# A change to a kernel

A Trainium2 kernel in Tile for eight cores. Each change is traced through the code before it is run; then its result is given, and at the end why.

## The inputs

From the reference program:

~~~python
D_MODEL = 1024
BATCH = 1
SEQ = 256
DEPTH = 1
HGRN_HEADS = 8
HGRN_DK = D_MODEL // HGRN_HEADS
HGRN_DV = D_MODEL // HGRN_HEADS
HGRN_CHUNK = 64
MOBA_HEADS = 8
MOBA_HD = D_MODEL // MOBA_HEADS
MOBA_BLOCK = 256
MOBA_TOPK = 3
MOBA_QCHUNK = 16
ROPE_THETA = 10000.0
D_FF = ((8 * D_MODEL + 3 * 256 - 1) // (3 * 256)) * 256
N_PROJ = 2 * HGRN_HEADS * HGRN_DK + 2 * HGRN_HEADS * HGRN_DV + 3 * MOBA_HEADS * MOBA_HD + 2 * D_MODEL
DN_ALPHA = (2.0 * DEPTH) ** 0.25
DN_BETA = (8.0 * DEPTH) ** -0.25
LN_EPS = 1e-5
RMS_EPS = 1e-6
kernel_name = 'hybrid_hgrn2_moba_deepnorm'
_drawn_inputs = setup_float32
def setup_float32(seed: int = 0) -> dict:
    key = jax.random.key(0)
    ks = jax.random.split(key, 16)
    def nrm(k, shape, scale):
        return jax.random.normal(k, shape, jnp.float32) * scale
    d_a = HGRN_HEADS * HGRN_DV
    d_b = MOBA_HEADS * MOBA_HD
    return {
        'x': nrm(ks[0], (BATCH, SEQ, D_MODEL), 1.0),
        'w_in': nrm(ks[1], (DEPTH, D_MODEL, N_PROJ), D_MODEL ** -0.5),
        'lb_logits': nrm(ks[2], (DEPTH + 1, HGRN_HEADS * HGRN_DK), 0.1),
        'hgrn_norm_w': 1.0 + nrm(ks[3], (DEPTH, d_a), 0.02),
        'w_branch_a': nrm(ks[4], (DEPTH, d_a, D_MODEL), d_a ** -0.5),
        'w_branch_b': nrm(ks[5], (DEPTH, d_b, D_MODEL), d_b ** -0.5),
        'b_gate': nrm(ks[6], (DEPTH, 2 * D_MODEL), 0.1),
        'w_out': nrm(ks[7], (DEPTH, D_MODEL, D_MODEL), D_MODEL ** -0.5 * DN_BETA),
        'ln1_w': 1.0 + nrm(ks[8], (DEPTH, D_MODEL), 0.02),
        'ln1_b': nrm(ks[9], (DEPTH, D_MODEL), 0.02),
        'w_ffn_in': nrm(ks[10], (DEPTH, D_MODEL, 2 * D_FF), D_MODEL ** -0.5),
        'w_ffn_down': nrm(ks[11], (DEPTH, D_FF, D_MODEL), D_FF ** -0.5 * DN_BETA),
        'ln2_w': 1.0 + nrm(ks[12], (DEPTH, D_MODEL), 0.02),
        'ln2_b': nrm(ks[13], (DEPTH, D_MODEL), 0.02),
    }
def setup_float32(seed=0):
    import zlib
    import numpy as np
    out = dict(_drawn_inputs(seed))
    spreads = {}
    factors = {'lb_logits': 8.0,
     'hgrn_norm_w': 24.97,
     'b_gate': 7.994,
     'ln1_w': 2.88,
     'ln1_b': 2.726,
     'ln2_w': 24.012,
     'ln2_b': 22.881,
     'w_branch_b': 3.19}
    for name, (base, spread) in spreads.items():
        noise = np.random.default_rng([zlib.crc32(name.encode()), seed]).standard_normal(out[name].shape)
        drawn = base * np.exp(spread * noise) if base else spread * noise
        out[name] = jnp.asarray(drawn.astype(out[name].dtype))
    for name, factor in factors.items():
        out[name] = (out[name] * factor).astype(out[name].dtype)
    return out
def setup_inputs():
    return {k: jnp.asarray(v).astype(jnp.bfloat16) for k, v in setup_float32(0).items()}
~~~

## The kernel

This version passes the check below.

~~~python
import numpy as np
import ml_dtypes
import concourse.bass as bass
import concourse.tile as tile
from concourse import mybir
from concourse.replica_groups import get_hbm_peer
BF = mybir.dt.bfloat16
F32 = mybir.dt.float32
A = mybir.AluOpType
AF = mybir.ActivationFunctionType
AX8 = ("core_a", "core_b", "hbm")
GROUP = [list(range(8))]
D = 1024
S = 256
NK = 8
FF = 2816
FC = FF // 8
ALPHA = 2.0 ** 0.25
LN_EPS = 1e-5
RMS_EPS = 1e-6
SCALE = 128 ** -0.5
LB_MIN = 5e-5
def input_shard_spec():
    return {
        "lb_logits": (None, AX8),
        "hgrn_norm_w": (None, AX8),
        "w_branch_a": (None, None, AX8),
        "w_branch_b": (None, None, AX8),
        "w_out": (None, None, AX8),
        "w_ffn_down": (None, AX8, None),
    }
def _rope_tables():
    half = 64
    inv = 10000.0 ** (-np.arange(half, dtype=np.float64) / half)
    ang = np.arange(S, dtype=np.float64)[None, :] * inv[:, None]
    c, s = np.cos(ang), np.sin(ang)
    t = np.concatenate([np.concatenate([c, c], 0), np.concatenate([-s, s], 0)], 1) * 128 ** -0.25
    return t.astype(ml_dtypes.bfloat16)
def _block_ones():
    i = np.arange(128) // 8
    return (i[:, None] == i[None, :]).astype(np.float32) / 1024
def kernel(tc: tile.TileContext, ins: dict, outs: list) -> None:
    nc = tc.nc
    V, SC, P, T, SY = nc.vector, nc.scalar, nc.gpsimd, nc.tensor, nc.sync
    out = outs[0]
    rope_d = nc.inline_tensor(_rope_tables(), name="rope_tab")
    bo_d = nc.inline_tensor(_block_ones(), name="blk_ones")
    with tc.sbuf_pool(name="sb", bufs=1) as sb, tc.psum_pool(name="ps", bufs=7) as pp, \
            tc.psum_pool(name="wp", bufs=1) as wpool:
        def tl(shape, dt, name):
            return sb.tile(shape, dt, name=name)
        def ps(name, dt=F32):
            n = 512 if dt == F32 else 1024
            return pp.tile([128, n], dt, name=name, tag="ps")
        xn = tl([128, 2, D], BF, "xn")
        xsrc = ins["x"][0].rearrange("(a p) d -> p a d", p=128)
        vrow = tl([32, 128], BF, "vrow")
        lrow = tl([2, 128], BF, "lrow")
        wz = tl([128, 512], BF, "wz")
        V.memset(vrow[:], 0.0)
        V.memset(wz[:], 0.0)
        SY.dma_start(out=lrow[:], in_=ins["lb_logits"][:, :])
        for a in range(2):
            SC.dma_start(out=xn[:, a, :], in_=xsrc[:, a, :])
        pid = SY.partition_id()
        pid_p = P.partition_id()
        wr = ins["w_in"][0].rearrange("(k p) n -> p k n", p=128)
        G_HQ, G_HF, G_HI, G_HG, G_MQ, G_MK, G_MV, G_GA, G_GB = range(9)
        wt = {}
        pair, odd = (pid >> 1).with_bounds(max_val=3), pid & 1
        def load_group(g):
            t = tl([128, NK, 128], BF, f"w{g}")
            SY.dma_start(out=t[:], in_=wr[:, :, bass.ds(pid * 128 + g * 1024, 128)])
            wt[g] = t
        def load_pair(g0, g1):
            t = tl([128, NK, 256], BF, f"w{g0}")
            SY.dma_start(out=t[:], in_=wr[:, :, bass.ds(pair * 256 + odd * ((g1 - g0) * 1024) + g0 * 1024, 256)])
            wt[g0] = t
        load_group(G_HF)
        load_group(G_HQ)
        rope = tl([128, 2, S], BF, "rope")
        load_pair(G_MQ, G_MK)
        load_pair(G_HI, G_MV)
        SY.dma_start(out=rope[:], in_=rope_d[:, :].rearrange("p (c t) -> p c t", c=2))
        load_group(G_HG)
        SY.dma_start(out=vrow[0:8, :], in_=ins["ln1_w"][0].rearrange("(r c) -> r c", c=128))
        SY.dma_start(out=vrow[8:16, :], in_=ins["ln1_b"][0].rearrange("(r c) -> r c", c=128))
        SY.dma_start(out=vrow[16:17, :], in_=ins["hgrn_norm_w"][:, :])
        SY.dma_start(out=vrow[17:19, :],
                     in_=ins["b_gate"][0, bass.ds(pair * 256 + odd * 1024, 256)].rearrange("(a n) -> a n", a=2))
        SY.dma_start(out=vrow[21:22, :], in_=ins["ln1_w"][:, bass.ds(pid * 128, 128)])
        SY.dma_start(out=vrow[22:23, :], in_=ins["ln1_b"][:, bass.ds(pid * 128, 128)])
        load_pair(G_GA, G_GB)
        wb = {}
        def load_w(nm, gate):
            t = tl([128, NK, 128], BF, nm + "_t")
            if gate:
                gate(t[0:1, 0, 0:1])
            SY.dma_start(out=t[:], in_=ins[nm][0].rearrange("(p k) n -> p k n", k=NK))
            wb[nm] = t
        def v_gate(ap):
            V.memset(ap, 0.0)
        def load_branch():
            load_w("w_branch_a", v_gate)
            load_w("w_branch_b", v_gate)
        def load_out():
            load_w("w_out", lambda ap: SC.activation(ap, wz[0:1, 0:1], AF.Copy))
        wfi = tl([128, NK, 2, FC], BF, "wfi")
        wfd = tl([128, 3, D], BF, "wfd")
        bo = tl([128, 128], F32, "bo")
        lnv = tl([128, 4, 128], BF, "lnv")
        wfsrc = ins["w_ffn_in"][0].rearrange("(k p) n -> p k n", p=128)
        def load_wfi(k, n, eng=V):
            if eng is V:
                V.memset(wfi[0:1, k:k + n, 0, 0:1], 0.0)
            else:
                SC.activation(wfi[0:1, k:k + n, 0, 0:1], wz[0:1, 0:n].unsqueeze(2), AF.Copy)
            for i in range(k, k + n):
                SY.dma_start(out=wfi[:, i], in_=wfsrc[:, i, :].rearrange("p (j f) -> p j f", j=2)
                             [:, :, bass.ds(pid * FC, FC)])
        def load_wfd():
            V.memset(wfd[0:1, 0, 0:1], 0.0)
            SY.dma_start(out=wfd[:, 0:2, :], in_=ins["w_ffn_down"][0, 0:256].rearrange("(k p) n -> p k n", p=128))
            V.memset(wfd[0:1, 2, 0:1], 0.0)
            SY.dma_start(out=wfd[0:96, 2, :], in_=ins["w_ffn_down"][0, 256:352])
        def load_tail():
            V.memset(bo[0:1, 0:1], 0.0)
            SY.dma_start(out=bo[:], in_=bo_d[:, :])
            for i, nm in enumerate(("ln1_w", "ln1_b", "ln2_w", "ln2_b")):
                v = ins[nm][0].rearrange("(j c) -> j c", c=128)
                V.memset(lnv[0:1, i, 0:1], 0.0)
                SY.dma_start(out=lnv[:, i, :], in_=v.unsqueeze(0).broadcast_to([16, 8, 128]))
        ident = tl([128, 128], BF, "ident")
        P.memset(ident[:], 1.0)
        P.affine_select(out=ident[:], in_=ident[:], compare_op=A.is_equal, fill=0.0, base=0,
                        pattern=[[-1, 128]], channel_multiplier=1)
        mneg = tl([128, 128], BF, "mneg")
        P.memset(mneg[:], 0.0)
        P.affine_select(out=mneg[:], in_=mneg[:], compare_op=A.is_ge, fill=-30000.0, base=0,
                        pattern=[[-1, 128]], channel_multiplier=1)
        m01 = tl([128, 128], BF, "m01")
        P.memset(m01[:], 1.0)
        P.affine_select(out=m01[:], in_=m01[:], compare_op=A.is_ge, fill=0.0, base=0,
                        pattern=[[1, 128]], channel_multiplier=-1)
        zrow = wz[0:1, 0:128]
        cst = tl([128, 8], F32, "cst")
        P.memset(cst[:, 0:1], 0.0)
        P.memset(cst[:, 1:2], LN_EPS)
        P.memset(cst[:, 2:3], -0.5)
        P.memset(cst[:, 3:4], RMS_EPS)
        P.memset(cst[:, 4:5], 40.0)
        eps3 = tl([128, 3], F32, "eps3")
        P.memset(eps3[:], 0.0)
        P.memset(eps3[:, 1:2], LN_EPS * 128)
        H = range(2)
        yaA = [tl([128, NK, 128], BF, f"yaA{h}") for h in H]
        ybA = [tl([128, NK, 128], BF, f"ybA{h}") for h in H]
        gA = [tl([128, NK, 128], BF, f"gA{h}") for h in H]
        rA = [tl([128, NK, 128], BF, f"rA{h}") for h in H]
        stA = [tl([128, NK, 3], F32, f"stA{h}") for h in H]
        rO = [tl([128, 128], BF, f"rO{h}") for h in H]
        pA = [tl([128, NK, 128], BF, f"pA{h}") for h in H]
        oA = [tl([128, D], BF, f"oA{h}") for h in H]
        QK, HV, GG = [tl([128, 2, S], BF, n) for n in ("QK", "HV", "GG")]
        shared = [t[:] for l in ((QK, HV, GG), yaA, ybA, gA, rA, stA, rO, pA, oA) for t in l]
        with tc.collective(replica_groups=GROUP, shared_outs=shared, sems=21) as cc:
            sems = list(cc.sems)
            def bcast(i, dst, src, **kw):
                inc = cc.remote_dma_broadcast_einops(dst, src, remote_sem=sems[i], local_sem=sems[20], **kw)
                cc.wait_inc(sems[20], nc.gpsimd.remote_dma_broadcast_local_sem_inc, acquire_for_writing=[src])
                cc.wait_inc(sems[i], inc, acquire=[dst])
            ET = mybir.EngineType
            def swap(i, dst, src):
                for arm in tc.SwitchCoreId([ET.Pool], n=128):
                    e = arm.logical % 2
                    peer = get_hbm_peer(arm.pa)
                    to = ((0x00ff, 1 - e, peer.peer_routing_id, peer.peer_pid),
                          (0xff00, e, arm.pa.rid, arm.pa.pnc))
                    cc.remote_dma_fused(
                        [bass.RemoteDMATransfer(
                            dma_engine_mask=m, srcs=[bass.Src(src[:, a, :])],
                            dsts=[bass.Dst(dst[:, e, :], rid=rid, pnc=pnc, write_sem=sems[i].sem)])
                            for m, a, rid, pnc in to], local_sem=sems[20])
                    cc.wait_inc(sems[20], 16, acquire_for_writing=[src[:]])
                cc.wait_inc(sems[i], 16, acquire=[dst[:]])
            man = tc.manual_schedule(engines={ET.PE, ET.Activation, ET.DVE, ET.Pool})
            man.__enter__()
            SC.preload_act_table_set("natural_log_exp_and_others")
            wps = wpool.tile([128, 512], F32, name="wps")
            def warm(n):
                for _ in range(n):
                    T.matmul(wps[:, 0:512], wz[:, 0:128], wz[:], start=True, stop=True)
            warm(6)
            xT = tl([128, NK, S], BF, "xT")
            for a in range(2):
                for q in range(2):
                    pt = ps(f"xt{a}{q}", BF)
                    for i in range(4):
                        k = 4 * q + i
                        T.transpose(pt[:, 128 * i:128 * (i + 1)], xn[:, a, 128 * k:128 * (k + 1)], ident[:])
                    dst = xT[:, 4 * q:4 * q + 4, 128 * a:128 * (a + 1)]
                    src = pt[:, 0:512].rearrange("p (k t) -> p k t", k=4)
                    if q == 0:
                        V.tensor_copy(dst, src)
                    else:
                        SC.activation(dst, src, AF.Copy)
            def projT(g, name, a=0):
                p = ps(name)
                for k in range(NK):
                    T.matmul(p[:, 0:S], wt[g][:, k, 128 * a:128 * (a + 1)], xT[:, k, :],
                             start=(k == 0), stop=(k == NK - 1))
                return p
            def projN(g, name, n=128):
                p = ps(name)
                for h in H:
                    for k in range(NK):
                        T.matmul(p[:, n * h:n * (h + 1)], xT[:, k, 128 * h:128 * (h + 1)], wt[g][:, k, :],
                                 start=(k == 0), stop=(k == NK - 1))
                return p
            pl = ps("pl", BF)
            T.transpose(pl[:, 0:2], lrow[:], ident[0:2, 0:2])
            lcol = tl([128, 2], F32, "lcol")
            V.tensor_copy(lcol[:], pl[:, 0:2])
            lt = tl([128, 8], F32, "lt")
            LD, LE, LP, LB, LBF, L1M = [slice(i, i + 1) for i in range(6)]
            V.tensor_tensor(lt[:, LD], lcol[:, 1:2], lcol[:, 0:1], A.subtract)
            V.tensor_scalar(lt[:, LD], lt[:, LD], 40.0, -40.0, A.min, A.max)
            SC.activation(lt[:, LE], lt[:, LD], AF.Exp)
            SC.activation(lt[:, LP], lt[:, LE], AF.Ln, bias=1.0)
            SC.activation(lt[:, LB], lt[:, LP], AF.Exp, scale=-1.0)
            p_hf = projT(G_HF, "p_hf")
            zc = tl([128, S], F32, "zc")
            V.tensor_scalar(zc[:], p_hf[:, 0:S], -40.0, None, A.max)
            V.tensor_scalar(lt[:, LBF], lt[:, LB], LB_MIN, None, A.max)
            V.tensor_tensor(lt[:, L1M], lt[:, LD], lt[:, LP], A.subtract)
            Ez = tl([128, S], F32, "Ez")
            SC.activation(Ez[:], zc[:], AF.Exp, scale=-1.0)
            l2 = tl([128, S], F32, "l2")
            SC.activation(l2[:], Ez[:], AF.Ln, scale=lt[:, LBF], bias=1.0)
            l1 = tl([128, S], F32, "l1")
            SC.activation(l1[:], Ez[:], AF.Ln, bias=1.0)
            warm(2)
            p_hq = projT(G_HQ, "p_hq")
            warm(2)
            qc = tl([128, S], F32, "qc")
            V.tensor_scalar(qc[:], p_hq[:, 0:S], -40.0, None, A.max)
            Eq = tl([128, S], F32, "Eq")
            SC.activation(Eq[:], qc[:], AF.Exp, scale=-1.0)
            G = tl([128, S], F32, "G")
            V.tensor_tensor_scan(G[:], l2[:], l1[:], 0.0, A.add, A.subtract)
            w1 = tl([128, S], F32, "w1")
            P.tensor_tensor(w1[:], zc[:], l1[:], A.add)
            lq = tl([128, S], F32, "lq")
            SC.activation(lq[:], Eq[:], AF.Ln, bias=1.0)
            Gv = G[:].rearrange("p (b s) -> p b s", s=16)
            aC = tl([128, S], F32, "aC")
            aCv = aC[:].rearrange("p (b s) -> p b s", s=16)
            V.tensor_tensor(aCv, Gv, Gv[:, :, 7:8].broadcast_to([128, 16, 16]), A.subtract)
            Mc = Gv[:, :, 7]
            ca = tl([128, 56], F32, "ca")
            M2 = Mc.rearrange("p (m u) -> p m u", u=2)
            M4 = Mc.rearrange("p (m u) -> p m u", u=4)
            M8 = Mc.rearrange("p (m u) -> p m u", u=8)
            c4 = lambda o: ca[:, o:o + 8].rearrange("p (m u) -> p m u", u=2)
            c8 = lambda o: ca[:, o:o + 8].rearrange("p (m u) -> p m u", u=4)
            kg = tl([128, S], F32, "kg")
            V.tensor_tensor(kg[:], w1[:], aC[:], A.add)
            aq = tl([128, S], F32, "aq")
            V.tensor_tensor(aq[:], aC[:], lq[:], A.subtract)
            P.tensor_tensor(ca[:, 0:8], M2[:, :, 1], M2[:, :, 0], A.subtract)
            P.tensor_tensor(c8(32), M8[:, :, 4:8], M8[:, :, 3:4].broadcast_to([128, 2, 4]), A.subtract)
            P.tensor_tensor(ca[:, 40:48], Mc[:, 7:8].broadcast_to([128, 8]), Mc[:, 0:8], A.subtract)
            P.tensor_tensor(ca[:, 48:56], Mc[:, 8:16], Mc[:, 7:8].broadcast_to([128, 8]), A.subtract)
            V.tensor_tensor(c4(8), M4[:, :, 1:2].broadcast_to([128, 4, 2]), M4[:, :, 0:2], A.subtract)
            V.tensor_tensor(c4(16), M4[:, :, 2:4], M4[:, :, 1:2].broadcast_to([128, 4, 2]), A.subtract)
            V.tensor_tensor(c8(24), M8[:, :, 3:4].broadcast_to([128, 2, 4]), M8[:, :, 0:4], A.subtract)
            qkr = tl([128, 2, S], BF, "qkr")
            p_qk = [projT(G_MQ, f"p_qk{a}", a) for a in range(2)]
            sw = tl([128, 2, S], BF, "sw")
            t0, t1 = [tl([128, 2, S], BF, f"qk_{i}") for i in range(2)]
            def rope_swap(a):
                p = p_qk[a][:, 0:S]
                SC.activation(sw[64:128, a, :], p[0:64, :], AF.Copy)
                SC.activation(sw[0:64, a, :], p[64:128, :], AF.Copy)
            def rope_t0(a):
                V.tensor_tensor(t0[:, a, :], p_qk[a][:, 0:S], rope[:, 0, :], A.mult)
            def rope_t1(a):
                V.tensor_tensor(t1[:, a, :], sw[:, a, :], rope[:, 1, :], A.mult)
            def rope_add(a):
                V.tensor_tensor(qkr[:, a, :], t0[:, a, :], t1[:, a, :], A.add)
            rope_swap(0)
            KC = tl([128, S], BF, "KC")
            SC.activation(KC[:], kg[:], AF.Exp, scale=-1.0, bias=lt[:, L1M])
            cf = tl([128, 56], F32, "cf")
            SC.activation(cf[:], ca[:], AF.Exp)
            eq = tl([128, S], F32, "eq")
            SC.activation(eq[:], aq[:], AF.Exp)
            rope_t0(0)
            rope_t0(1)
            rope_swap(1)
            rope_t1(0)
            QC = tl([128, S], BF, "QC")
            V.tensor_tensor(QC[:], p_hq[:, 0:S], eq[:], A.mult)
            rope_add(0)
            rope_t1(1)
            KB = tl([128, 8, 2, 16], BF, "KB")
            KC2 = KC[:].rearrange("p (m u s) -> p m u s", u=2, s=16)
            V.tensor_copy(KB[:, :, 1, :], KC2[:, :, 1, :])
            rope_add(1)
            load_branch()
            def lvl(src, b, first, off, name, eng=V):
                n = 128 // b
                u = b // 16
                t = tl([128, n, u, 16], BF, name)
                sv = src[:].rearrange("p (m w u s) -> p m w u s", w=2, u=u, s=16)
                eng.tensor_tensor(t[:], sv[:, :, 0 if first else 1],
                                  cf[:, off:off + n * u].rearrange("p (m u) -> p m u", u=u)
                                  .unsqueeze(3).broadcast_to([128, n, u, 16]), A.mult)
                return t[:].rearrange("p m u s -> p (m u s)")
            K64 = lvl(KC, 64, True, 24, "K64", P)
            K32 = lvl(KC, 32, True, 8, "K32", P)
            K128 = lvl(KC, 128, True, 40, "K128", P)
            Q64 = lvl(QC, 64, False, 32, "Q64", P)
            swap(17, QK, qkr)
            qr, kr = QK[:, 0, :], QK[:, 1, :]
            V.tensor_tensor(KB[:, :, 0, :], KC2[:, :, 0, :],
                            cf[:, 0:8].unsqueeze(2).broadcast_to([128, 8, 16]), A.mult)
            Q32 = lvl(QC, 32, False, 16, "Q32")
            Q128 = lvl(QC, 128, False, 48, "Q128", P)
            KBf = KB[:].rearrange("p m u s -> p m (u s)")
            hvl = tl([128, 2, S], BF, "hvl")
            p_hv = projN(G_HI, "p_hv", 256)
            for h in H:
                SC.activation(hvl[:, :, 128 * h:128 * (h + 1)],
                              p_hv[:, S * h:S * (h + 1)].rearrange("p (a c) -> p a c", a=2), AF.Copy)
            swap(18, HV, hvl)
            load_out()
            load_wfi(0, 3, SC)
            hv, mv = [HV[:, j, :].rearrange("p (h c) -> p h c", h=2) for j in range(2)]
            def hgrn_scores(h):
                a_ps = ps(f"a{h}")
                T.matmul(a_ps[:, 0:128], zrow, zrow, start=True, stop=False)
                for b in range(4):
                    m = 4 * h + b
                    t0 = 128 * h + 32 * b
                    T.matmul(a_ps[32 * b:32 * b + 16, 32 * b:32 * b + 16], KC[:, t0:t0 + 16], QC[:, t0:t0 + 16],
                             start=False, stop=False)
                    T.matmul(a_ps[32 * b:32 * b + 32, 32 * b + 16:32 * b + 32], KBf[:, m, :],
                             QC[:, t0 + 16:t0 + 32], start=False, stop=False)
                for b in range(2):
                    o = 32 * (2 * h + b)
                    T.matmul(a_ps[64 * b:64 * b + 32, 64 * b + 32:64 * b + 64], K32[:, o:o + 32], Q32[:, o:o + 32],
                             start=False, stop=False)
                T.matmul(a_ps[0:64, 64:128], K64[:, 64 * h:64 * h + 64], Q64[:, 64 * h:64 * h + 64],
                         start=False, stop=False)
                T.matmul(a_ps[:, 0:128], zrow, zrow, start=False, stop=True)
                return a_ps
            def hgrn_mask(h, a_ps):
                aT = tl([128, 128], BF, f"aT{h}")
                V.tensor_tensor(aT[:], a_ps[:, 0:128], m01[:], A.mult)
                return aT
            def hgrn_mm(h, aT, aT2):
                o_ps = ps(f"o{h}")
                if h:
                    T.matmul(o_ps[:, 0:128], aT2[:], hv[:, 0, :], start=True, stop=False)
                T.matmul(o_ps[:, 0:128], aT[:], hv[:, h, :], start=(h == 0), stop=True)
                return o_ps
            def hgrn_sq(h, o_ps):
                st = tl([128, 4], F32, f"rst{h}")
                sq = tl([128, 128], BF, f"rsq{h}")
                SC.activation(sq[:], o_ps[:, 0:128], AF.Square, scale=128 ** -0.5, accum_out=st[:, 0:1])
                return st
            def hgrn_y(h, o_ps, st):
                y = tl([128, 128], BF, f"ya{h}")
                V.scalar_tensor_tensor(y[:], o_ps[:, 0:128], st[:, 1:2], hgs[:, 128 * h:128 * (h + 1)],
                                       A.mult, A.mult)
                return y
            def hgrn_send(h, y):
                yt = ps(f"yt{h}", BF)
                T.transpose(yt[:, 0:128], y[:], ident[:])
                yT = tl([128, 128], BF, f"yaT{h}")
                V.tensor_scalar(yT[:], yt[:, 0:128], vcol[:, 16:17], None, A.mult)
                bcast(2 * h + 1, yaA[h][:], yT[:], repeat="R (a k) t -> S (R a) k t", sizes=dict(k=8))
            def att_scores(h):
                n = 128 * (h + 1)
                s_ps = ps(f"s{h}")
                T.matmul(s_ps[:, 0:n], qr[:, 128 * h:128 * (h + 1)], kr[:, 0:n], start=True, stop=False)
                T.matmul(s_ps[:, n - 128:n], ident[:], mneg[:], start=False, stop=True)
                return s_ps
            def att_max(h, s_ps):
                sm = tl([128, 4], F32, f"sm{h}")
                V.reduce_max(sm[:, 0:1], s_ps[:, 0:128 * (h + 1)], axis=mybir.AxisListType.X, negate=True)
                return sm
            def att_exp(h, s_ps, sm):
                n = 128 * (h + 1)
                pr = tl([128, n], BF, f"pr{h}")
                SC.activation(pr[:], s_ps[:, 0:n], AF.Exp, bias=sm[:, 0:1], accum_out=sm[:, 2:3])
                return pr, sm
            def att_norm(h, pr, sm):
                n = 128 * (h + 1)
                pn = tl([128, n], BF, f"pn{h}")
                V.tensor_scalar(pn[:], pr[:], sm[:, 3:4], None, A.mult)
                return pn
            def att_tr(h, pn):
                n = 128 * (h + 1)
                pt = ps(f"pt{h}", BF)
                for j in range(h + 1):
                    T.transpose(pt[:, 128 * j:128 * (j + 1)], pn[:, 128 * j:128 * (j + 1)], ident[:])
                pT = tl([128, n], BF, f"pT{h}")
                V.tensor_copy(pT[:], pt[:, 0:n])
                return pT
            y_ps = [None, None]
            def att_mm(h, pT):
                y_ps[h] = ps(f"yb{h}")
                for j in range(h + 1):
                    T.matmul(y_ps[h][:, 0:128], mv[:, j, :], pT[:, 128 * j:128 * (j + 1)],
                             start=(j == 0), stop=(j == h))
            def att_send(h):
                yT = tl([128, 128], BF, f"ybT{h}")
                V.tensor_copy(yT[:], y_ps[h][:, 0:128])
                bcast(2 * h, ybA[h][:], yT[:], repeat="R (a k) t -> S (R a) k t", sizes=dict(k=8))
            p_hg = projN(G_HG, "p_hg")
            hgt = [tl([128, S], F32, f"hg{i}") for i in range(5)]
            SC.activation(hgt[0][:], p_hg[:, 0:S], AF.Relu, bias=cst[:, 4:5])
            s0 = att_scores(0)
            s1 = att_scores(1)
            pv = ps("pv", BF)
            T.transpose(pv[:, 0:32], vrow[:], ident[0:32, 0:32])
            sm0 = att_max(0, s0)
            SC.activation(hgt[1][:], hgt[0][:], AF.Exp, scale=-1.0, bias=cst[:, 4:5])
            a0 = hgrn_scores(0)
            e0 = att_exp(0, s0, sm0)
            sm1 = att_max(1, s1)
            a1 = hgrn_scores(1)
            SC.activation(hgt[2][:], hgt[1][:], AF.Ln, bias=1.0)
            aT0 = hgrn_mask(0, a0)
            a2 = ps("a2")
            T.matmul(a2[:, 0:128], K128, Q128, start=True, stop=True)
            e1 = att_exp(1, s1, sm1)
            o0 = hgrn_mm(0, aT0, None)
            hgs = hgt[4]
            p_g = [ps(f"p_g{a}") for a in range(2)]
            def gate_mm(a, k0, k1):
                for k in range(k0, k1):
                    T.matmul(p_g[a][:, 0:S], wt[G_GA][:, k, 128 * a:128 * (a + 1)], xT[:, k, :],
                             start=(k == 0), stop=(k == NK - 1))
            gate_mm(0, 0, 4)
            vcol = tl([128, 32], F32, "vcol")
            V.tensor_copy(vcol[:], pv[:, 0:32])
            vh = tl([128, 8], F32, "vh")
            P.tensor_scalar(vh[:, 0:6], vcol[:, 16:22], 0.5, None, A.mult)
            V.reciprocal(e0[1][:, 3:4], e0[1][:, 2:3])
            aT1 = hgrn_mask(1, a1)
            pn0 = att_norm(0, *e0)
            aT2 = tl([128, 128], BF, "aT2")
            V.tensor_copy(aT2[:], a2[:, 0:128])
            rsq0 = hgrn_sq(0, o0)
            SC.activation(hgt[3][:], hgt[2][:], AF.Exp, scale=-1.0)
            SC.activation(rsq0[:, 2:3], rsq0[:, 0:1], AF.Ln, bias=cst[:, 3:4])
            pT0 = att_tr(0, pn0)
            o1 = hgrn_mm(1, aT1, aT2)
            gate_mm(0, 4, 8)
            rsq1 = hgrn_sq(1, o1)
            SC.activation(rsq0[:, 1:2], rsq0[:, 2:3], AF.Exp, scale=-0.5)
            SC.preload_act_table_set("silu_and_others")
            V.reciprocal(e1[1][:, 3:4], e1[1][:, 2:3])
            pn1 = att_norm(1, *e1)
            V.tensor_tensor(hgs[:], p_hg[:, 0:S], hgt[3][:], A.mult)
            xoa = tl([128, 2, 128], F32, "xoa")
            P.tensor_scalar(xoa[:], xn[:, :, bass.ds(pid_p * 128, 128)], ALPHA, None, A.mult)
            att_mm(0, pT0)
            att_send(0)
            P.tensor_scalar(rsq1[:, 2:3], rsq1[:, 0:1], RMS_EPS, None, A.add)
            P.tensor_tensor(rsq1[:, 1:2], rsq1[:, 2:3], cst[:, 2:3], A.pow)
            gate_mm(1, 0, 4)
            y0 = hgrn_y(0, o0, rsq0)
            pT1 = att_tr(1, pn1)
            gate_mm(1, 4, 5)
            hgrn_send(0, y0)
            gate_mm(1, 5, 8)
            att_mm(1, pT1)
            y1 = hgrn_y(1, o1, rsq1)
            ggl = tl([128, 2, S], BF, "ggl")
            for a in range(2):
                SC.activation(ggl[:, a, :], p_g[a][:, 0:S], AF.Tanh, scale=0.5, bias=vh[:, 1 + a:2 + a])
            SC.preload_act_table_set("natural_log_exp_and_others")
            swap(19, GG, ggl)
            att_send(1)
            hgrn_send(1, y1)
            def merge(h):
                ts = slice(128 * h, 128 * (h + 1))
                m = []
                for j, w, y in ((1, wb["w_branch_b"], ybA[h]), (0, wb["w_branch_a"], yaA[h])):
                    z = ps(f"z{j}{h}")
                    for k in range(NK):
                        T.matmul(z[:, 0:128], w[:, k, :], y[:, k, :], start=(k == 0), stop=(k == NK - 1))
                    t = tl([128, 128], BF, f"m{j}{h}")
                    V.scalar_tensor_tensor(t[:], GG[:, j, ts], 1.0, z[:, 0:128], A.add, A.mult)
                    m.append(t)
                g = tl([128, 128], BF, f"g{h}")
                V.tensor_tensor(g[:], m[0][:], m[1][:], A.add)
                bcast(4 + h, gA[h][:], g[:], repeat="R (a k) t -> S (R a) k t", sizes=dict(k=8))
            wo = wb["w_out"]
            rN = [tl([128, 128], BF, f"rN{h}") for h in H]
            def mix(h):
                rn = ps(f"rn{h}")
                for k in range(NK):
                    T.matmul(rn[:, 0:128], gA[h][:, k, :], wo[:, k, :], start=(k == 0), stop=(k == NK - 1))
                st = tl([128, 3], F32, f"pst{h}")
                V.scalar_tensor_tensor(rN[h][:], rn[:, 0:128], 0.5, xoa[:, h, :], A.mult, A.add,
                                       accum_out=st[:, 0:1])
                return st
            def mix_sq(h, st):
                sq = tl([128, 128], BF, f"rnsq{h}")
                V.scalar_tensor_tensor(sq[:], rN[h][:], 1.0, rN[h][:], A.mult, A.mult, accum_out=st[:, 1:2])
                V.tensor_scalar(st[:, 2:3], st[:, 0:1], -1.0 / D, None, A.mult)
                bcast(8 + h, stA[h][:], st[:], repeat="R p f -> S p R f")
            def ln1_red(h):
                o = tl([128, 8], F32, f"ln1{h}")
                V.tensor_reduce(o[:, 0:3], stA[h][:].rearrange("p r f -> p f r"), axis=mybir.AxisListType.X, op=A.add)
                return o
            def ln1_stats(h, o):
                V.scalar_tensor_tensor(o[:, 3:4], o[:, 0:1], o[:, 2:3], o[:, 1:2], A.mult, A.add)
                SC.activation(o[:, 4:5], o[:, 3:4], AF.Ln, scale=1.0 / D, bias=cst[:, 1:2])
                SC.activation(o[:, 5:6], o[:, 4:5], AF.Exp, scale=-0.5)
                return o[:, 2:3], o[:, 5:6]
            def center(eng, dst, src, o):
                eng.tensor_scalar(dst, src, *o, A.add, A.mult)
            xh = [tl([128, 128], BF, f"xh{h}") for h in H]
            def send_own(h):
                bcast(10 + h, rO[h][:], xh[h][:], rearrange="R (S p) c -> S (p R) c")
            def ffn_mm(h, x, k0, k1, hp=None):
                hp = hp or [ps(f"h{j}{h}") for j in range(2)]
                for k in range(k0, k1):
                    for j in range(2):
                        T.matmul(hp[j][:, 0:FC], x[:, k, :], wfi[:, k, j, :], start=(k == 0), stop=(k == NK - 1))
                return hp
            def ffn_act(h, hp):
                s = tl([128, FC], BF, f"fs{h}")
                SC.activation(s[:], hp[0][:, 0:FC], AF.Silu)
                act = tl([128, FC], BF, f"act{h}")
                V.tensor_tensor(act[:], hp[1][:, 0:FC], s[:], A.mult)
                return act
            def ffn_tr(h, act, dve=False):
                at = ps(f"at{h}", BF)
                T.transpose(at[:, 0:128], act[:, 0:128], ident[:])
                T.transpose(at[:, 128:256], act[:, 128:256], ident[:])
                T.transpose(at[0:96, 256:384], act[:, 256:352], ident[:])
                aT = tl([128, 3, 128], BF, f"actT{h}")
                V.tensor_copy(aT[:, 0:2, :], at[:, 0:256].rearrange("p (f t) -> p f t", f=2))
                if dve:
                    V.tensor_copy(aT[0:96, 2, :], at[0:96, 256:384])
                else:
                    SC.activation(aT[0:96, 2, :], at[0:96, 256:384], AF.Copy)
                return aT
            def ffn_down(h, aT, n, f0=0, f1=3, dp=None):
                dp = dp or ps(f"dp{n}{h}")
                for f in range(f0, f1):
                    kk = 128 if f < 2 else 96
                    T.matmul(dp[:, 0:512], aT[0:kk, f, :], wfd[0:kk, f, :].rearrange("p (j n c) -> p n j c", n=2, c=128)[:, n],
                             start=(f == 0), stop=(f == 2))
                return dp
            parts = [tl([128, 2, 512], BF, f"part{h}") for h in H]
            def part_copy(h, n, dp):
                part = parts[h]
                if h == 0:
                    dst = part[:].rearrange("p a b -> p (a b)").rearrange("p (j n c) -> p n j c", n=2, c=128)[:, n]
                    src = dp[:, 0:512].rearrange("p (j c) -> p j c", c=128)
                if h == 0:
                    SC.activation(dst, src, AF.Copy)
                if h == 0 and n:
                    bcast(12, pA[0][:], part[:].rearrange("p a b -> p (a b)"), rearrange="R (S p) (j c) -> S (p j) R c",
                          sizes=dict(j=8))
            def own(h):
                t = tl([128, 128], F32, f"x1n{h}")
                V.tensor_tensor(t[:], rO[h][:], lnv[:, 0, :], A.mult)
                V.tensor_tensor(t[:], t[:], lnv[:, 1, :], A.add)
                return t
            def final_sum(h, x1):
                yp = ps(f"yp{h}")
                for r in range(NK):
                    T.matmul(yp[:, 0:128], ident[:], pA[h][:, r, :], start=(r == 0), stop=(r == NK - 1))
                z = tl([128, 128], F32, f"z2{h}")
                st = tl([128, 3], F32, f"fst{h}")
                V.scalar_tensor_tensor(z[:], x1[:], ALPHA, yp[:, 0:128], A.mult, A.add, accum_out=st[:, 0:1])
                V.tensor_scalar(st[:, 2:3], st[:, 0:1], -1.0, None, A.mult)
                sq = tl([128, 128], BF, f"fsq{h}")
                V.scalar_tensor_tensor(sq[:], z[:], 1.0, z[:], A.mult, A.mult, accum_out=st[:, 1:2])
                return z, st
            fob = [tl([128, 128], BF, f"fob{h}") for h in H]
            def final_ln(h, z, st):
                bp = ps(f"bp2{h}")
                T.matmul(bp[:, 0:3], bo[:], eps3[:], start=True, stop=False)
                T.matmul(bp[:, 0:3], bo[:], st[:], start=False, stop=True)
                o = tl([128, 8], F32, f"fln{h}")
                V.tensor_scalar(o[:, 1:2], bp[:, 0:1], bp[:, 2:3], bp[:, 1:2], A.mult, A.add)
                SC.activation(o[:, 3:4], o[:, 1:2], AF.Ln)
                SC.activation(o[:, 2:3], o[:, 3:4], AF.Exp, scale=-0.5)
                t = tl([128, 128], F32, f"fo{h}")
                V.scalar_tensor_tensor(t[:], z[:], bp[:, 0:1], lnv[:, 2, :], A.subtract, A.mult)
                return t, o
            def final_out(h, t, o):
                ob = fob[h]
                V.scalar_tensor_tensor(ob[:], t[:], o[:, 2:3], lnv[:, 3, :], A.mult, A.add)
                bcast(14 + h, oA[h][:], ob[:], repeat="R (p j) c -> S (R p) (j c)", sizes=dict(j=8))
                SY.dma_start(out=out[0, 128 * h:128 * (h + 1), :], in_=oA[h][:])
            merge(0)
            load_wfi(3, 2)
            merge(1)
            mix_sq(0, mix(0))
            bcast(6, rA[0][:], rN[0][:], repeat="R p c -> S p R c")
            load_wfi(5, 2)
            warm(4)
            so0 = ln1_stats(0, ln1_red(0))
            st1 = mix(1)
            warm(4)
            x0 = tl([128, NK, 128], BF, "x0")
            x1T0 = tl([128, NK, 128], BF, "x1T0")
            xt0 = {}
            def x1n(k, eng=V):
                center(eng, x0[:, k:k + 2, :], rA[0][:, k:k + 2, :], so0)
            def x1tr(k):
                for i in range(k, k + 2):
                    xt0[i] = ps(f"x0t{i}", BF)
                    T.transpose(xt0[i][:, 0:128], x0[:, i, :], ident[:])
            def x1t(k):
                src = xt0[k][:, 0:128]
                if k % 2:
                    SC.activation(x1T0[:, k, :], src, AF.Identity, scale=vcol[:, k:k + 1], bias=vcol[:, 8 + k:9 + k])
                else:
                    V.tensor_scalar(x1T0[:, k, :], src, vcol[:, k:k + 1], vcol[:, 8 + k:9 + k], A.mult, A.add)
            x1n(0)
            mix_sq(1, st1)
            load_wfi(7, 1)
            load_wfd()
            x1n(6, P)
            x1n(2)
            x1tr(0)
            x1tr(2)
            x1t(1)
            x1t(0)
            o1 = ln1_red(1)
            x1n(4)
            x1t(3)
            so1 = ln1_stats(1, o1)
            x1t(2)
            hp0 = ffn_mm(0, x1T0, 0, 1)
            x1tr(4)
            ffn_mm(0, x1T0, 1, 2, hp0)
            x1t(5)
            x1t(4)
            center(V, xh[1][:], rN[1][:], so1)
            x1tr(6)
            x1t(7)
            x1t(6)
            SC.preload_act_table_set("silu_and_others")
            center(P, xh[0][:], rN[0][:], so0)
            ffn_mm(0, x1T0, 2, 4, hp0)
            xt1 = ps("x1t", BF)
            T.transpose(xt1[:, 0:128], xh[1][:], ident[:])
            rT = tl([128, 128], BF, "rT")
            V.tensor_scalar(rT[:], xt1[:, 0:128], vcol[:, 21:22], vcol[:, 22:23], A.mult, A.add)
            bcast(7, rA[1][:], rT[:], repeat="R p t -> S p R t")
            send_own(0)
            send_own(1)
            load_tail()
            ffn_mm(0, x1T0, 4, 8, hp0)
            hp1 = ffn_mm(1, rA[1], 0, 4)
            act0 = ffn_act(0, hp0)
            aT0 = ffn_tr(0, act0)
            ffn_mm(1, rA[1], 4, 8, hp1)
            s1 = tl([128, FC], BF, "fs1")
            act1 = tl([128, FC], BF, "act1")
            at1 = ps("at1", BF)
            aT1 = tl([128, 3, 128], BF, "actT1")
            CS = (slice(0, 256), slice(256, FC))
            for c in CS:
                SC.activation(s1[:, c], hp1[0][:, c], AF.Silu)
            dn0 = ffn_down(0, aT0, 0)
            for c in CS:
                V.tensor_tensor(act1[:, c], hp1[1][:, c], s1[:, c], A.mult)
            part_copy(0, 0, dn0)
            dn0b = ffn_down(0, aT0, 1, 0, 1)
            for f in range(2):
                T.transpose(at1[:, 128 * f:128 * (f + 1)], act1[:, 128 * f:128 * (f + 1)], ident[:])
            V.tensor_copy(aT1[:, 0:2, :], at1[:, 0:256].rearrange("p (f t) -> p f t", f=2))
            at1b = ps("at1b", BF)
            T.transpose(at1b[0:96, 0:128], act1[:, 256:352], ident[:])
            V.tensor_copy(aT1[0:96, 2, :], at1b[0:96, 0:128])
            ffn_down(0, aT0, 1, 1, 3, dn0b)
            part_copy(0, 1, dn0b)
            for n in range(2):
                for u in range(2):
                    dp = ps(f"dp{n}{u}1")
                    for f in range(3):
                        kk = 128 if f < 2 else 96
                        T.matmul(dp[:, 0:256], aT1[0:kk, f, :],
                                 wfd[0:kk, f, :].rearrange("p (j n c) -> p n j c", n=2, c=128)[:, n, 2 * u:2 * u + 2],
                                 start=(f == 0), stop=(f == 2))
                    dst = parts[1][:, n, 256 * u:256 * (u + 1)]
                    if u == 0:
                        V.tensor_copy(dst, dp[:, 0:256])
                    else:
                        SC.activation(dst, dp[:, 0:256], AF.Copy)
                bcast(13 + 3 * n, pA[1][n::2], parts[1][:, n, :], rearrange="R (S p) (j c) -> S (p j) R c",
                      sizes=dict(j=4))
            SC.preload_act_table_set("natural_log_exp_and_others")
            x1_0 = own(0)
            x1_1 = own(1)
            z0 = final_sum(0, x1_0)
            z1 = final_sum(1, x1_1)
            f0 = final_ln(0, *z0)
            f1 = final_ln(1, *z1)
            final_out(0, *f0)
            final_out(1, *f1)
            P.memset(fob[1][0:1, 0:1], 0.0)
            man.__exit__(None, None, None)
~~~

## The check

Each version is built for the chip and then run in the instruction-level simulator with its race detector on. The run must end, and the outputs must be finite and agree with the reference within bounds. A version can fail by a data race, a semaphore race, a deadlock, NaN or inf, wrong values, a read of memory that it has not written, or a refusal by the build. The simulator fills memory that was never written with NaN and refuses most reads of bytes that still belong to an earlier tile. Tile gives a tile its slot at its first write; tiles of one tag take their slots in the order in which the code first writes them, while other ready work may be reordered; a deadlock over slots is found when the kernel is built.

## Change 1, to the kernel above

~~~diff
--- before.py
+++ after.py
@@ -3,6 +3,7 @@
 import concourse.bass as bass
 import concourse.tile as tile
 from concourse import mybir
+from concourse.libnrt import PhysicalAddress, get_dma_mask_from_physical, logical_to_physical_core_id
 from concourse.replica_groups import get_hbm_peer
 BF = mybir.dt.bfloat16
 F32 = mybir.dt.float32
@@ -160,9 +161,9 @@
         stA = [tl([128, NK, 3], F32, f"stA{h}") for h in H]
         rO = [tl([128, 128], BF, f"rO{h}") for h in H]
         pA = [tl([128, NK, 128], BF, f"pA{h}") for h in H]
-        oA = [tl([128, D], BF, f"oA{h}") for h in H]
+        yd = [nc.dram_tensor(f"yd{h}", [128, D], BF) for h in H]
         QK, HV, GG = [tl([128, 2, S], BF, n) for n in ("QK", "HV", "GG")]
-        shared = [t[:] for l in ((QK, HV, GG), yaA, ybA, gA, rA, stA, rO, pA, oA) for t in l]
+        shared = [t[:] for l in ((QK, HV, GG), yaA, ybA, gA, rA, stA, rO, pA) for t in l] + [y[:, :] for y in yd]
         with tc.collective(replica_groups=GROUP, shared_outs=shared, sems=21) as cc:
             sems = list(cc.sems)
             def bcast(i, dst, src, **kw):
@@ -183,6 +184,23 @@
                             for m, a, rid, pnc in to], local_sem=sems[20])
                     cc.wait_inc(sems[20], 16, acquire_for_writing=[src[:]])
                 cc.wait_inc(sems[i], 16, acquire=[dst[:]])
+            def gather(i, h, dst, src):
+                for arm in tc.SwitchCoreId([ET.Pool, ET.SP], n=128):
+                    r = arm.logical % 8
+                    root = logical_to_physical_core_id(arm.logical - r)
+                    pa = PhysicalAddress.from_phys(root)
+                    mask = get_dma_mask_from_physical(arm.pa.phys, root)
+                    cc.remote_dma_fused(
+                        [bass.RemoteDMATransfer(
+                            dma_engine_mask=mask, srcs=[bass.Src(src[:])],
+                            dsts=[bass.Dst(dst[16 * r:16 * (r + 1), :].rearrange("p (j c) -> (p j) c", j=8),
+                                           rid=pa.rid, pnc=pa.pnc, write_sem=sems[i].sem)])], local_sem=sems[20])
+                    cc.wait_inc(sems[20], bin(mask).count("1"), acquire_for_writing=[src[:]])
+                    if r == 0:
+                        n = sum(bin(get_dma_mask_from_physical(logical_to_physical_core_id(arm.logical + q), root))
+                                .count("1") for q in range(8))
+                        cc.wait_inc(sems[i], n, acquire=[dst[:, :]])
+                        SY.dma_start(out=out[0, 128 * h:128 * (h + 1), :], in_=dst[:, :])
             man = tc.manual_schedule(engines={ET.PE, ET.Activation, ET.DVE, ET.Pool})
             man.__enter__()
             SC.preload_act_table_set("natural_log_exp_and_others")
@@ -602,8 +620,7 @@
             def final_out(h, t, o):
                 ob = fob[h]
                 V.scalar_tensor_tensor(ob[:], t[:], o[:, 2:3], lnv[:, 3, :], A.mult, A.add)
-                bcast(14 + h, oA[h][:], ob[:], repeat="R (p j) c -> S (R p) (j c)", sizes=dict(j=8))
-                SY.dma_start(out=out[0, 128 * h:128 * (h + 1), :], in_=oA[h][:])
+                gather(14 + h, h, yd[h], ob)
             merge(0)
             load_wfi(3, 2)
             merge(1)
~~~

### Trace

1. The diff, hunk by hunk.
 - The import hunk adds `PhysicalAddress`, `get_dma_mask_from_physical` and `logical_to_physical_core_id`.
 - The allocation hunk drops `oA[0..1]` (SBUF, [128, 1024] BF) and adds `yd[0..1]`, DRAM tensors of the same shape. `shared` lists `yd` in place of `oA`.
 - The helper hunk adds `gather(i, h, dst, src)`. It is a Pool and SP switch over 128 core ids, with one remote transfer per arm, a wait on `sems[20]`, and in arms with `r == 0` a wait on `sems[i]` and an output DMA.
 - The `final_out` hunk replaces `bcast(14 + h, ...)` and the unconditional output DMA by `gather(14 + h, h, yd[h], ob)`.

2. Removed names. `oA` was used in its allocation, in `shared`, and in the two removed lines of `final_out`. No printed use is left. SBUF use falls by 2 × 2048 bytes per partition, so no space question arises. Semaphores 14 and 15 keep their role; the second-half partial sends use `13 + 3 * n`, which is 13 and 16, so there is no clash.

3. Does the source hold the rows that the new destination expects? `send_own` uses `"R (S p) c -> S (p R) c"`: core S receives 16 tokens, and partition 8p + R holds feature block R of its local token p. `pA` uses `(p j)` likewise, and `_block_ones` sums groups of 8 partitions. So `ob` partition 8p + j holds token 16r + p, features 128j to 128j + 127.

4. Destination indices. `dst[16 * r:16 * (r + 1), :].rearrange("p (j c) -> (p j) c", j=8)` has row step 1024 and block step 128, and 8 × 128 = 1024, so `(p j)` merges into one dimension of 128 with step 128. For r = 0 it covers rows 0 to 15, for r = 3 rows 48 to 63, for r = 7 rows 112 to 127. Partition 8p + j lands at row 16r + p, column 128j. The old pattern `"R (p j) c -> S (R p) (j c)"` gives the same place. The eight slices are disjoint and cover all 128 rows, so the root's DMA reads no unwritten byte.

5. Legality of operands. Source [128, 128] BF in SBUF and destination 128 × 128 BF in DRAM have equal shapes and dtypes, so there is no cast. The source takes partitions from dim 0. The destination is DRAM, so the partition rule does not bind it. The Trainium skill's hang page speaks of "a remote DMA into HBM" as an ordinary kind of remote write, so an HBM target is possible. Whether `shared_outs` takes a DRAM access pattern rests on the builder, whose lines are not printed.

6. Increment counts. In `swap`, masks `0x00ff` and `0xff00` have eight engines each, and the waits are 16 on both the local and the receive semaphore: one increment per engine. `gather` waits for `bin(mask).count("1")` on `sems[20]`, one per engine of its single transfer. The root sums the popcounts of the masks from q = 0 to 7, using the same function with the same argument order (sender, root) as the senders. With r = 0, `arm.logical + q` runs over exactly the eight members. The root's own send is included, since the root's arm also issues its transfer before the wait. Sent and awaited totals agree even if masks differ in width.

7. Can popcounts that differ between arms upset `sems[20]`? Each core executes one arm and waits for that arm's own count. `swap` already calls `wait_inc(sems[20], 16, ...)` in each of 128 arms while a core takes only one, so the wait is necessarily accounted per taken arm, or a core would await 128 × 16. How unequal counts are joined after the switch is not printed. After `gather(14)` only `gather(15)` uses `sems[20]`. This stays a residual doubt, not a finding.

8. Can increments for half 0 satisfy the wait for half 1? Half 0 uses `sems[14]` and `yd[0]`, half 1 `sems[15]` and `yd[1]`. Each is used once. A fast core sending half 1 early touches neither the semaphore nor the buffer of half 0. Closed by `gather(14 + h, h, yd[h], ob)`.

9. Is the root's read ordered after the remote writes? `cc.wait_inc(sems[i], n, acquire=[dst[:, :]])` precedes `SY.dma_start(out=..., in_=dst[:, :])`, and the DMA reads the acquired range. The Trainium skill's DMA page states that each engine's semaphore write is strongly ordered after that engine's data and that only the full count means all data landed. The full count n is awaited. The switch lists `ET.SP` as well as `ET.Pool`, so the SP instruction lies in an engine covered by the arm. No unordered read is found.

10. Deadlock. The root may sit in `gather(14)` until all members have sent half 0. A member's half 0 needs `final_ln(0, ...)`, which needs the `pA[0]` parts sent by `bcast(12, ...)`. Those are sent much earlier in the program on every core, root included. Nothing in half 0 needs the root's half 1 send in `gather(15)`. Both `final_ln` calls are traced before the first `gather`. Non-root cores do not wait on `sems[14]` or `sems[15]`, and nobody increments those there. SP's weight and table loads feed earlier work, so they precede the SP switch through data dependences. No cycle closes.

11. Source lifetime. The wait with `acquire_for_writing=[src[:]]` belongs to each `fob[h]`. The retained `P.memset(fob[1][0:1, 0:1], 0.0)` writes `fob[1]` and is therefore behind the last send's local completion, as before. `fob[0]` is not written again. No write into a source in flight exists.

12. Who writes `out`? Before, all eight cores wrote both halves. Now only arms with `arm.logical % 8 == 0` do: out rows 0 to 127 from `yd[0]` and 128 to 255 from `yd[1]`, complete on that core. The other seven cores leave their `out` untouched. Should the check read every core's copy, NaN would appear there. The printed lines carry an input shard specification but no output one, and the check speaks of "the outputs" without naming a core. Which copy is compared is left out, so no fault follows from a printed line.

13. Hang conditions from remote writes next to crossbar transposes: no `transpose=True` DMA is in the kernel; its transposes are TensorE ones. The warning does not apply.

14. Weighing. Addresses, counts, semaphore separation and the order of the root's read all close. What remains rests on unseen behaviour: acceptance of DRAM in `shared_outs`, unequal counts across arms, and which core's output is compared. The largest is the last, which would show as NaN. The riskiest new access is the root's SP read of `yd[h]`, and it is closed by `cc.wait_inc(sems[i], n, acquire=[dst[:, :]])`. The forecast is a pass.

Verdict before the run: it passes the check (chance of passing: 66 in 100).

### Result

The version passed the check.

## Why change 1 passed

A near version produced NaN or inf:

~~~text
concourse.bass_interp.WorkerFailure: Worker process crashed during simulation: 2 (exit code 1), 3 (exit code 1), 4 (exit code 1), 5 (exit code 1), 6 (exit code 1), 7 (exit code 1), 8 (exit code 1)
Worker 2 raised bass_rust.NonfiniteError: yd0 has 131072 nan elements, 100%
(The other workers' errors are in this exception's `raised`, and on stderr.)
~~~

From that version to this one:

~~~diff
--- before.py
+++ after.py
@@ -185,6 +185,6 @@
                     cc.wait_inc(sems[20], 16, acquire_for_writing=[src[:]])
                 cc.wait_inc(sems[i], 16, acquire=[dst[:]])
-            def gather(i, dst, src):
-                for arm in tc.SwitchCoreId([ET.Pool], n=128):
+            def gather(i, h, dst, src):
+                for arm in tc.SwitchCoreId([ET.Pool, ET.SP], n=128):
                     r = arm.logical % 8
                     root = logical_to_physical_core_id(arm.logical - r)
@@ -201,4 +201,5 @@
                                 .count("1") for q in range(8))
                         cc.wait_inc(sems[i], n, acquire=[dst[:, :]])
+                        SY.dma_start(out=out[0, 128 * h:128 * (h + 1), :], in_=dst[:, :])
             man = tc.manual_schedule(engines={ET.PE, ET.Activation, ET.DVE, ET.Pool})
             man.__enter__()
@@ -620,6 +621,5 @@
                 ob = fob[h]
                 V.scalar_tensor_tensor(ob[:], t[:], o[:, 2:3], lnv[:, 3, :], A.mult, A.add)
-                gather(14 + h, yd[h], ob)
-                SY.dma_start(out=out[0, 128 * h:128 * (h + 1), :], in_=yd[h][:, :])
+                gather(14 + h, h, yd[h], ob)
             merge(0)
             load_wfi(3, 2)
~~~

The weak spot is who reads `yd[h]`. Every sender's destination carries `rid=pa.rid, pnc=pa.pnc` of `root`, so only the core with `r == 0` receives bytes in `yd[h]`. On the other seven cores it stays unwritten, which the simulator shows as NaN.

The near version put `SY.dma_start(out=out[0, 128 * h:128 * (h + 1), :], in_=yd[h][:, :])` after the join in `final_out`, so every core read its own copy. The message fits: `yd0 has 131072 nan elements, 100%` is 128 × 1024, a whole unwritten buffer. Workers 2 to 8 are listed as crashed and worker 1 is not, so worker 1 is likely the root.

This version issues the DMA under `if r == 0:` and names `ET.SP` in the switch, so only the root reads. `cc.wait_inc` executes nothing itself; it makes the later read of `dst` wait for this arm's count `n`. That `n` sums the popcounts of the same masks the eight senders use, and the eight 16-row slices cover all 128 rows.

The deciding rule, that memory never written is filled with NaN, comes from the check's description, and the message bears it out.

On a chip. No chip run of this version is shown, and a pass in the simulator leaves that open.

The trace in hindsight. The forecast was right. Steps 4, 6 and 9 carried it: full coverage, matching counts, and a read that waits for `n`. Step 12 saw that only `r == 0` arms write `out`, but no step asked what the other cores hold in `yd[h]`, which is the near version's fault.

Step 10 is false where it says "Non-root cores do not wait on `sems[14]` or `sems[15]`, and nobody increments those there": the join pads the other arms up to the largest total `n`, and announced counts are waited for at the kernel's end.

Steps 5, 7 and 12 left doubts on unprinted behaviour. The pass settles, for the simulator, that DRAM in `shared_outs`, unequal counts across arms (`n` against none on `sems[i]`; the mask widths behind step 7's `sems[20]` counts are not printed) and `out` written only by root arms are accepted.

To carry over. When an all-core broadcast becomes a gather to one root, check that every read of the gathered buffer sits in the root's arm, on an engine the switch covers, because the other cores' copies are never written.
